# A change to a kernel

A Trainium2 kernel in Tile. Each change is traced through the code before it is run; then its result is given, and at the end why.

## The inputs

From the reference program:

~~~python
D_MODEL = 1024
BATCH = 1
SEQ = 256
DEPTH = 1
MEM_LEN = 256
MLA_NOPE = 128
MLA_ROPE = 64
MLA_V = 128
MLA_HEADS = D_MODEL // MLA_V
MLA_KV_RANK = 256
GLA_HEADS = 4
GLA_DK = D_MODEL // 2 // GLA_HEADS
GLA_DV = D_MODEL // GLA_HEADS
GLA_GATE_RANK = 16
GLA_GATE_NORMALIZER = 16.0
GLA_CHUNK = 64
MEM_HEADS = 4
MEM_DQK = 64
MEM_DV = D_MODEL // MEM_HEADS
N_BRANCHES = 3
D_FF = 4 * D_MODEL
ATTN_BLOCK = 128
ROPE_THETA = 10000.0
EPS = 1e-6
IN_SPLITS = (
    MLA_HEADS * (MLA_NOPE + MLA_ROPE),
    MLA_KV_RANK,
    MLA_ROPE,
    GLA_HEADS * GLA_DK,
    GLA_HEADS * GLA_DK,
    GLA_HEADS * GLA_DV,
    GLA_GATE_RANK,
    GLA_HEADS * GLA_DV,
    MEM_HEADS * MEM_DQK,
    N_BRANCHES * D_MODEL,
)
D_IN = sum(IN_SPLITS)
GRID_W = 64
CTX_LEN = 256
HEAD_DIM = 64
A_HEADS = 8
A_KV_HEADS = 2
A_GROUPS = A_HEADS // A_KV_HEADS
B_HEADS = 8
B_KV_HEADS = 2
B_GROUPS = B_HEADS // B_KV_HEADS
WINDOW = 128
BLOCK = 128
D_FF_2 = 2816
CONV_WIDTH = 3
LN_EPS = 1e-5
N_MOD = 6
def setup_inputs(seed=0):
    out = dict(first_inputs(seed))
    for name, value in second_inputs(seed + 1).items():
        if name != "x":
            out[name + "_2"] = value
    return out
def setup_inputs(seed=0):
    import zlib
    import numpy as np
    out = dict(_drawn_inputs(seed))
    spreads = {}
    factors = {'g_mix': 4.041,
     'b_gate': 8.0,
     'g_ckv': 8.0,
     'g_q_nope': 8.0,
     'g_k_nope': 8.0,
     'g_q_rope': 8.0,
     'g_k_rope': 8.0,
     'b_gla_gate': 8.0,
     'g_gla_out': 8.0,
     'g_mem': 8.0,
     'g_q_mem': 8.0,
     'g_k_mem': 8.0,
     'g_ffn': 3.334,
     'ctx_2': 8.0,
     'c_ctx_2': 6.141,
     'b_mod_2': 5.738,
     'b_in_2': 8.0,
     'attn_sink_2': 8.0,
     'q_norm_g_2': 8.0,
     'k_norm_g_2': 8.0,
     'w_branch_b_2': 2.958,
     'ln1_b_2': 2.876,
     'conv_b_2': 8.0,
     'ln2_b_2': 2.85}
    for name, (base, spread) in spreads.items():
        noise = np.random.default_rng([zlib.crc32(name.encode()), seed]).standard_normal(out[name].shape)
        drawn = base * np.exp(spread * noise) if base else spread * noise
        out[name] = jnp.asarray(drawn.astype(out[name].dtype))
    for name, factor in factors.items():
        out[name] = (out[name] * factor).astype(out[name].dtype)
    return out
~~~

## The kernel

This version passes the check below. Parts that the changes do not touch are left out, as marked.

~~~python
from contextlib import ExitStack
import numpy as np
import concourse.bass as bass
import concourse.tile as tile
from concourse import mybir
from concourse._compat import with_exitstack
F32 = mybir.dt.float32
F32R = mybir.dt.float32r
BF16 = mybir.dt.bfloat16
I32 = mybir.dt.int32
U8 = mybir.dt.uint8
AF = mybir.ActivationFunctionType
ALU = mybir.AluOpType
AX = mybir.AxisListType
PSUM = bass.MemoryType.PSUM
D = 1024
T = 256
KT = D // 128
EPS = 1e-6
LN_EPS = 1e-5
ALPHA = 2.0 ** 0.25
NEG = -1e30
LEVELS = (1, 2, 4, 8, 16, 32, 64, 128)
N_FF2 = 22
HALF = 1024
MODP = 4.0
MOD_ORDER = (0, 1, 3, 4, 2, 5)
def _slots(*fields):
    out, n = {}, 0
    for name, w in fields:
        out[name] = (n, n + w)
        n += w
    return out, n
VEC, NVEC = _slots(
# ... lines 35 to 37 left out
ROW, NROW = _slots(("gq_rope", 64), ("gk_rope", 64), ("qn2", 64), ("kn2", 64), ("sink", 8))
CST, NCST = _slots(("ident", 128), ("causal", 128), ("up", 128), ("lo", 128), ("inv", 32), ("ax", 256))
CAUSAL, UP, LO = 0, 1, 2
class Line:
    def __init__(self, gen, t):
        self.gen, self.t, self.done = gen, t, False
class Order:
    def __init__(self, nc):
        self.e = {"PE": 0.0, "A": 0.0, "V": 0.0, "G": 0.0}
        self.cur = Line(None, 0.0)
        self.lines = []
        self.raw = {"A": nc.scalar, "V": nc.vector, "G": nc.gpsimd}
    def charge(self, eng, us):
        start = max(self.e[eng], self.cur.t)
        self.e[eng] = self.cur.t = start + us
    def spawn(self, gen, t=None):
        line = Line(gen, self.e["PE"] if t is None else t)
        self.lines.append(line)
        return line
    def advance(self, line):
        prev, self.cur = self.cur, line
        try:
            next(line.gen)
        except StopIteration:
            line.done = True
            self.lines.remove(line)
        self.cur = prev
    def poll(self):
        while True:
            now = self.e["PE"]
            line = next((x for x in self.lines if x.t <= now), None)
            if line is None:
                return
            self.advance(line)
    def step(self):
        if not self.lines:
            return False
        line = min(self.lines, key=lambda x: x.t)
        self.e["PE"] = max(self.e["PE"], line.t)
        self.advance(line)
        return True
class Engine:
    def __init__(self, order, name):
        self.order, self.name, self.eng = order, name, order.raw[name]
    def __getattr__(self, op):
        f = getattr(self.eng, op)
        name, order = self.name, self.order
        def call(*args, **kw):
            o = kw.get("out", args[0] if args else None)
            n = 1
            for w in o.shape[1:]:
                n *= w
            if op in ("reduce_max", "reduce_sum", "bn_stats"):
                src = kw.get("in_", args[1] if len(args) > 1 else o)
                n = 1
                for w in src.shape[1:]:
                    n *= w
            if name == "A":
                us = 0.2 + 0.00085 * n + (0.1 if kw.get("accum_out") is not None else 0)
            elif name == "V":
                us = 0.15 + 0.00106 * n
            elif kw.get("op") == ALU.pow:
                us = 0.15 + 0.18 * n
            elif op == "tensor_tensor":
# ... lines 102 to 109 left out
def kernel_body(ctx: ExitStack, tc: tile.TileContext, d, out):
    nc = tc.nc
    SY = nc.sync
    od = Order(nc)
    V, A, G = Engine(od, "V"), Engine(od, "A"), Engine(od, "G")
    const = ctx.enter_context(tc.tile_pool(name="const", bufs=1))
    wp = ctx.enter_context(tc.tile_pool(name="wp", bufs=3))
    big = ctx.enter_context(tc.tile_pool(name="big", bufs=8))
    midp = ctx.enter_context(tc.tile_pool(name="midp", bufs=8))
    t5p = ctx.enter_context(tc.tile_pool(name="t5p", bufs=15))
    tmp = ctx.enter_context(tc.tile_pool(name="tmp", bufs=24))
    psp = ctx.enter_context(tc.tile_pool(name="psp", bufs=1, space=PSUM))
    uid = [0]
    def nm(s):
        uid[0] += 1
        return f"{s}_{uid[0]}"
    banks = [psp.tile([128, 512], F32, tag=f"ps{i}", name=f"ps{i}") for i in range(8)]
    bank_free = {i: 0.0 for i in range(8)}
    bank_of = {}
    def bank():
        if not bank_free:
            return None
        i = min(bank_free, key=bank_free.get)
        t = bank_free.pop(i)
        od.cur.t = max(od.cur.t, t)
        bank_of[id(banks[i])] = i
        return banks[i]
    def free(*bs):
        for b in bs:
            bank_free[bank_of.pop(id(b))] = od.cur.t
    def n_free():
        return sum(t <= od.e["PE"] + 0.2 for t in bank_free.values())
    def until(cond):
        while not cond():
            od.cur.t = max(od.cur.t, od.e["PE"]) + 0.2
            yield
    def sm(w, name="s"):
        if w > 32:
            return t5p.tile([128, 512], F32, tag="C", name=nm(name))[:, :w]
        return tmp.tile([128, 32], F32, tag="s", name=nm(name))[:, :w]
    def t5(dt=F32, name="t5"):
        return t5p.tile([128, 512], dt, tag="C", name=nm(name))
    def mid(dt=F32, name="mid"):
        return midp.tile([128, 1024], dt, tag="B", name=nm(name))
    def bigt(dt=F32, name="big"):
        return big.tile([128, 2048], dt, tag="A", name=nm(name))
    def two(t):
        return t.rearrange("p (t v) -> p t v", t=2)
    def k_t(t):
        return t.rearrange("p (k t) -> p k t", t=T)
    def act3():
        return k_t(bigt(F32R, "ah")), k_t(bigt(F32R, "al"))
    def tok(t):
        return slice(t * 128, (t + 1) * 128)
    def mm(o, lhsT, rhs, start, stop):
        nc.tensor.matmul(o, lhsT=lhsT, rhs=rhs, start=start, stop=stop)
        n = 1
        for w in rhs.shape[1:]:
            n *= w
        if rhs.dtype == F32R:
            us = 0.00042 * n
        elif rhs.dtype == BF16:
            us = 0.00045 * n
        else:
            us = max(0.11, 0.00168 * n) * {32: 0.27, 64: 0.53}.get(lhsT.shape[-1], 1.0)
        od.charge("PE", us)
    def mm3(o, lh, ll, rh, rl, start, stop):
        mm(o, lh, rh, start, False)
        mm(o, lh, rl, False, False)
        mm(o, ll, rh, False, stop)
    def tp(o, src):
        nc.tensor.transpose(o, src, ident)
        od.charge("PE", 0.109)
    chunks = []
    st = {}
    def sub_engine(t):
        if st.get("calm") or max(od.e["V"], t) + 1.2 <= max(od.e["G"], t) + 2.7:
            return V
        return G
    class Stream:
        def __init__(self):
            self.raws, self.n_dma, self.n_split, self.n_next, self.split, self.t_dma = {}, 0, 0, 0, {}, 3.0
        def dma(self, upto):
            while self.n_dma < min(upto, len(chunks)):
                c = self.n_dma
                src, n = chunks[c][:2]
                raw = wp.tile([128, 2 * HALF], F32, tag="raw", name=nm("raw"))
                SY.dma_start(out=raw[:, :2 * n], in_=src)
                self.t_dma = max(self.t_dma, od.e["PE"]) + 2.8 * n / HALF
                self.raws[c] = (raw, self.t_dma)
                self.n_dma += 1
        def ahead(self, upto):
            while self.n_split < min(upto, 2 * len(chunks)):
                c, i = divmod(self.n_split, 2)
                n = chunks[c][1]
                raw, t = self.raws[c]
                src = raw[:, i * n:(i + 1) * n]
                h = wp.tile([128, HALF], F32R, tag="wh", name=nm("wh"))
                l = wp.tile([128, HALF], F32R, tag="wl", name=nm("wl"))
                prev, od.cur = od.cur, Line(None, t)
                if len(chunks[c]) > 2:
                    sub_engine(t).tensor_tensor(out=src, in0=src, in1=chunks[c][2](), op=ALU.mult)
                if od.e["A"] <= od.e["V"] + 0.8:
                    A.copy(h[:, :n], src)
                else:
                    V.tensor_copy(h[:, :n], src)
                sub_engine(od.cur.t).tensor_tensor(
                    out=l[:, :n], in0=src, in1=h[:, :n].bitcast(F32), op=ALU.subtract)
                self.split[self.n_split] = (h[:, :n], l[:, :n], od.cur.t)
                od.cur = prev
                if i == 1:
                    self.raws.pop(c)
                self.n_split += 1
                self.dma((self.n_split // 2) + 3)
        def next(self):
            i = self.n_next
            self.n_next += 1
            self.ahead(i + 3)
            h, l, t = self.split.pop(i)
            od.cur.t = max(od.cur.t, t)
            return h, l
        def take(self, n):
            i = self.n_next
            self.ahead(i + n)
            self.n_next += n
            return [self.split.pop(i + k) for k in range(n)]
    ws = Stream()
    lines = {}
    def track(key, line):
        lines.setdefault(key, []).append(line)
    def u_fm(x, post, key=None, nk=KT, quantum=2):
        while n_free() < 1:
            yield "wait"
        xh, xl = st[x]
        ps = bank()
        for c in range(2):
            h, l = ws.next()
            wh, wl = (a.rearrange("p (k c) -> p k c", k=nk) for a in (h, l))
            o = ps[:, c * 256:(c + 1) * 256]
            for k in range(nk):
                mm3(o, wh[:, k, :], wl[:, k, :], xh[:, k, :], xl[:, k, :], k == 0, k == nk - 1)
                if k % quantum == quantum - 1:
                    yield
        track(key, od.spawn(post(ps)))
    def u_tm(nh, n, x, post, key=None, nk=KT):
        while n_free() < 2:
            yield "wait"
        xh, xl = st[x]
        ps = [bank(), bank()]
        per = nk // nh
        for i in range(nh):
            h, l = ws.next()
            wh, wl = (a.rearrange("p (k c) -> p k c", k=per) for a in (h, l))
            for t in range(2):
                for k in range(per):
                    kk = i * per + k
                    o = ps[t][:, :n]
                    mm(o, xh[:, kk, tok(t)], wh[:, k, :], kk == 0, False)
                    mm(o, xh[:, kk, tok(t)], wl[:, k, :], False, False)
                    mm(o, xl[:, kk, tok(t)], wh[:, k, :], False, kk == nk - 1)
                    yield
                if i == nh - 1:
                    track(key, od.spawn(post(ps[t], t)))
    def u_out(ks, nk, xs):
# ... lines 274 to 277 left out
        ps = st["po"]
        for k in ks:
            h, l = ws.next()
            xh, xl = xs(k)
            for t in range(2):
                for c in range(2):
                    o = ps[t * 2 + c]
                    cc = slice(c * 512, (c + 1) * 512)
                    mm(o, xh[:, tok(t)], h[:, cc], k == 0, False)
                    mm(o, xh[:, tok(t)], l[:, cc], False, False)
                    mm(o, xl[:, tok(t)], h[:, cc], False, k == nk - 1)
                    yield
    def u_out_last(ks, nk, xs, post, key):
        ps = st["po"]
        hs = ws.take(len(ks))
        for t in range(2):
            for i, k in enumerate(ks):
                h, l, ready_t = hs[i]
                xh, xl = xs(k)
                od.cur.t = max(od.cur.t, ready_t)
                for c in range(2):
                    o = ps[t * 2 + c]
                    cc = slice(c * 512, (c + 1) * 512)
                    mm(o, xh[:, tok(t)], h[:, cc], k == 0, False)
                    mm(o, xh[:, tok(t)], l[:, cc], False, False)
                    mm(o, xl[:, tok(t)], h[:, cc], False, k == nk - 1)
                    yield
                if t == 1:
                    ws.ahead(ws.n_next + i + 1)
            track(key, od.spawn(post(t, ps)))
    def u_tm_first(n, x, post, key):
        while n_free() < 2:
            yield "wait"
        xh, xl = st[x]
        ps = [bank(), bank()]
        hs = ws.take(3)
        per = KT // 4
        for t, first in ((0, True), (1, True), (0, False), (1, False)):
            while not (x, t) in st:
                yield "wait"
            if t == 0 and not first:
                hs = [ws.next() + (0.0,)]
            for i, (h, l, ready_t) in enumerate(hs):
                od.cur.t = max(od.cur.t, ready_t)
                wh, wl = (a.rearrange("p (k c) -> p k c", k=per) for a in (h, l))
                for k in range(per):
                    kk = (i if first else 3) * per + k
                    o = ps[t][:, :n]
                    mm(o, xh[:, kk, tok(t)], wh[:, k, :], kk == 0, False)
                    mm(o, xh[:, kk, tok(t)], wl[:, k, :], False, False)
                    mm(o, xl[:, kk, tok(t)], wh[:, k, :], False, kk == KT - 1)
                    yield
                if t == 1 and first:
                    ws.ahead(ws.n_next + i + 1)
            if not first:
                track(key, od.spawn(post(ps[t], t)))
    def need(*lines):
        while not all(x.done for x in lines):
            yield "wait"
    def run(main):
        line = Line(main, 0.0)
# ... lines 339 to 352 left out
    vec = const.tile([128, NVEC], F32, name="vec")
    row = const.tile([128, NROW], F32, name="row")
    cst = const.tile([128, NCST], F32, name="cst")
    lmask = const.tile([128, 8, 128], U8, name="lmask")
    def vc(name, i=0, n=1):
        a = VEC[name][0] + i
        return vec[:, a:a + n]
    def rw(name):
        return row[:, ROW[name][0]:ROW[name][1]]
    def cs(name):
        return cst[:, CST[name][0]:CST[name][1]]
    ident = cs("ident")
    neghalf = const.tile([128, 16], F32, name="neghalf")
    one = const.tile([128, 1], F32, name="one")
    identb = const.tile([128, 128], BF16, name="identb")
    maskb = const.tile([128, 3, 128], BF16, name="maskb")
    def rstd_of(ss, n, eps, scale):
        v = sm(n, "rv")
        G.tensor_scalar(out=v, in0=ss, scalar1=scale, scalar2=eps, op0=ALU.mult, op1=ALU.add)
        r = sm(n, "rr")
        G.tensor_tensor(out=r, in0=v, in1=neghalf[:, :n], op=ALU.pow)
        return r
    def split_act(src, hi, lo):
        A.copy(hi, src)
        V.tensor_tensor(out=lo, in0=src, in1=hi.bitcast(F32), op=ALU.subtract)
    def bc(ap, n):
        return ap.unsqueeze(2).to_broadcast([128, ap.shape[1], n])
    def heads(ap, w=64):
        return ap.rearrange("p (n w) -> p n w", w=w)
    def rms_rows(src, g_row, dst):
        ss = sm(1, "ss")
        A.activation(out=dst, in_=src, func=AF.Square, accum_out=ss)
        yield
        r = rstd_of(ss, 1, EPS, 1.0 / D)
        yield
        V.scalar_tensor_tensor(out=dst, in0=src, scalar=r, in1=g_row, op0=ALU.mult, op1=ALU.mult)
        yield
    def tm_to_fm(s, t, xh, xl, scale=None, bias=None, nk=KT):
        for k0 in range(0, nk, 4):
            m = min(4, nk - k0)
            yield from until(lambda: n_free() >= 1)
            ps = bank()
            for k in range(m):
                tp(ps[:, k * 128:(k + 1) * 128], s[:, (k0 + k) * 128:(k0 + k + 1) * 128])
            yield
            if scale is None:
                f = ps[:, :m * 128]
            else:
                f = t5(name="tf")
                for k in range(m):
                    kk = slice(k * 128, (k + 1) * 128)
                    if k % 2 or bias is None:
                        A.activation(out=f[:, kk], in_=ps[:, kk], func=AF.Identity, scale=scale(k0 + k),
                                     bias=bias(k0 + k) if bias else 0.0)
                    else:
                        V.tensor_scalar(out=f[:, kk], in0=ps[:, kk], scalar1=scale(k0 + k), scalar2=bias(k0 + k),
                                        op0=ALU.mult, op1=ALU.add)
            fv = f[:, :m * 128].rearrange("p (k t) -> p k t", k=m)
            split_act(fv, xh[:, k0:k0 + m, tok(t)], xl[:, k0:k0 + m, tok(t)])
            free(ps)
            yield
    def rope(src, n, ctab, stab, half, dst):
        w = n * 64
        a, b = sm(w if w > 32 else 64, "ra"), sm(w if w > 32 else 64, "rb")
        E2 = G if n > 2 else V
        V.tensor_tensor(out=heads(a), in0=heads(src), in1=ctab.unsqueeze(1).to_broadcast([128, n, 64]), op=ALU.mult)
        E2.tensor_tensor(out=heads(b), in0=heads(src), in1=stab.unsqueeze(1).to_broadcast([128, n, 64]), op=ALU.mult)
        yield
        def v(x):
            return x.rearrange("p (m two f) -> p m two f", two=2, f=half)
        av, bv, ov = v(a), v(b), v(dst)
        V.tensor_tensor(out=ov[:, :, 0, :], in0=av[:, :, 0, :], in1=bv[:, :, 1, :], op=ALU.subtract)
        V.tensor_tensor(out=ov[:, :, 1, :], in0=av[:, :, 1, :], in1=bv[:, :, 0, :], op=ALU.add)
        yield
    def head_rms(src, n, w, dst):
        sq = sm(n * w, "sq")
        A.activation(out=sq, in_=src, func=AF.Square)
        yield
        ss = sm(n, "hs")
        V.reduce_sum(ss, heads(sq, w), axis=AX.X)
        yield
        r = rstd_of(ss, n, EPS, 1.0 / w)
        yield
        V.tensor_tensor(out=heads(dst, w), in0=heads(src, w), in1=bc(r, w), op=ALU.mult)
    def to_T(src, dst, t, scale=None):
        n = src.shape[1] // 128
        yield from until(lambda: n_free() >= 1)
        pt = bank()
        for i in range(n):
            tp(pt[:, i * 128:(i + 1) * 128], src[:, i * 128:(i + 1) * 128])
        yield
        pv = pt[:, :n * 128].rearrange("p (i t) -> p i t", i=n)
        if scale is None:
            A.copy(dst[:, :, tok(t)], pv)
        else:
            A.activation(out=dst[:, :, tok(t)], in_=pv, func=AF.Identity, scale=scale)
        free(pt)
    def copy_out(dst):
        def post(ps, t):
            A.copy(dst(t), ps)
            free(ps)
            yield
        return post
    tabs = {}
    def load_small():
        SY.dma_start(out=vec, in_=d["vec"])
        SY.dma_start(out=row, in_=d["row"])
# ... lines 460 to 472 left out
        def chain(t):
            y = mid(name="xs")
            yield from rms_rows(x_t[t], gmix, y)
            yield from tm_to_fm(y, t, hh, hl)
        return [od.spawn(chain(t), 4.0) for t in range(2)]
    def rope_tables():
        C1, C2, C3 = 6.28125, 0.0019340515136718750, 1.2556659146778925e-06
        pos_i = const.tile([128, 2], I32, name="pos_i")
        nc.gpsimd.dma_start(out=pos_i, in_=d["pos"])
        V.tensor_copy(identb, ident)
        V.tensor_copy(maskb.rearrange("p a b -> p (a b)"), cst[:, CST["causal"][0]:CST["lo"][1]])
        pos = const.tile([128, 2], F32, name="pos")
        V.tensor_copy(pos, pos_i)
        ang = const.tile([128, 2, 32], F32, name="ang")
        for t in range(2):
            V.tensor_scalar(out=ang[:, t, :], in0=cs("inv"), scalar1=pos[:, t:t + 1], scalar2=None, op0=ALU.mult)
        kk_ = const.tile([128, 2, 32], F32, name="kk_")
        V.tensor_scalar(out=kk_, in0=ang, scalar1=float(1.0 / (2 * np.pi)), scalar2=None, op0=ALU.mult)
        V.tensor_scalar(out=kk_, in0=kk_, scalar1=12582912.0, scalar2=None, op0=ALU.add)
        V.tensor_scalar(out=kk_, in0=kk_, scalar1=-12582912.0, scalar2=None, op0=ALU.add)
        for cc in (C1, C2, C3):
            V.scalar_tensor_tensor(out=ang, in0=kk_, scalar=-cc, in1=ang, op0=ALU.mult, op1=ALU.add)
        V.tensor_scalar(out=ang, in0=ang, scalar1=3.141592, scalar2=-3.141592, op0=ALU.min, op1=ALU.max)
        yield
        sin1 = const.tile([128, 2, 32], F32, name="sin1")
        cos1 = const.tile([128, 2, 32], F32, name="cos1")
        A.activation(out=sin1, in_=ang, func=AF.Sin)
        A.activation(out=cos1, in_=ang, func=AF.Sin, scale=0.5)
        yield
        V.tensor_tensor(out=cos1, in0=cos1, in1=cos1, op=ALU.mult)
        V.tensor_scalar(out=cos1, in0=cos1, scalar1=-2.0, scalar2=1.0, op0=ALU.mult, op1=ALU.add)
        for which, tb in (("c", cos1), ("s", sin1)):
            for q, g in (("q", "gq_rope"), ("k", "gk_rope")):
                o = const.tile([128, 2, 64], F32, name=f"tab_{q}_{which}")
# ... lines 507 to 512 left out
        for i, which in enumerate(("c", "s")):
            tabs["a", which] = ax[:, i]
            for q, g in (("q2", "qn2"), ("k2", "kn2")):
                o = const.tile([128, 2, 64], F32, name=f"tab_{q}_{which}")
                V.tensor_tensor(out=o, in0=ax[:, i], in1=rw(g).unsqueeze(1).to_broadcast([128, 2, 64]), op=ALU.mult)
                tabs[q, which] = o
        bgh = const.tile([128, 24], F32, name="bgh")
        V.tensor_scalar(out=bgh, in0=vc("b_gate", 0, 24), scalar1=0.5, scalar2=None, op0=ALU.mult)
        bg2 = const.tile([128, 16], F32, name="bg2")
        V.tensor_scalar(out=bg2, in0=vc("b_g2", 0, 16), scalar1=0.5, scalar2=None, op0=ALU.mult)
        ggh = const.tile([128, 2], F32, name="ggh")
        V.tensor_scalar(out=ggh, in0=vc("g_gla", 0, 2), scalar1=0.5, scalar2=None, op0=ALU.mult)
        st["bgh"], st["bg2"], st["ggh"] = bgh, bg2, ggh
        cT = const.tile([128, 8, 2], F32, name="cT")
        G.memset(ones, 1.0)
        for i, name in enumerate(("c", "cc")):
            th = sm(8, "cth")
            A.activation(out=th, in_=vc(name, 0, 8), func=AF.Tanh, scale=0.5)
            V.scalar_tensor_tensor(out=th, in0=th, scalar=1.0, in1=vc(name, 0, 8), op0=ALU.add, op1=ALU.mult)
            V.tensor_scalar(out=cT[:, :, i], in0=th, scalar1=0.5, scalar2=None, op0=ALU.mult)
        st["cv"] = cT
    mod = const.tile([128, 48, 2], F32, name="mod")
    ones = const.tile([128, 128], F32, name="ones")
    def mod_worker():
        steps = [(m, k) for m in MOD_ORDER for k in range(8)]
        raws, at = {}, {}
        def load(i):
            if i < len(steps):
                m, k = steps[i]
                raws[i] = wp.tile([128, 1024], F32, tag="rawm", name=nm("rawm"), bufs=2)
                at[i] = max(od.cur.t, od.e["A"]) + 4.0
                nc.scalar.dma_start(out=raws[i], in_=d["w_mod"][m, k])
        load(0)
        od.cur.t += 4.0
        yield
        for i, (m, k) in enumerate(steps):
            load(i + 1)
            yield from until(lambda: od.cur.t >= at[i])
            yield from until(lambda: od.e["V"] <= od.e["PE"] + (0.2 if m not in st["urgent"] else 2.0))
            if k == 0:
                if m == 2:
                    yield from until(lambda: "ffn1" in st)
                accs = [wp.tile([128, 1024], F32, tag="macc", name=nm("macc"), bufs=2) for _ in range(2 if m < 2 else 1)]
            src = raws.pop(i)
            for v, acc in enumerate(accs):
                c = st["cv"][:, k, v:v + 1]
                if k == 0:
                    V.tensor_scalar(out=acc, in0=src, scalar1=c, scalar2=None, op0=ALU.mult)
                else:
                    V.scalar_tensor_tensor(out=acc, in0=src, scalar=c, in1=acc, op0=ALU.mult, op1=ALU.add)
            od.cur.t = max(od.cur.t, od.e["PE"]) + 1.0
            yield
            if k == 7:
                track(("mod", m), od.spawn(mod_post(m, accs), max(od.cur.t, od.e["V"]) + MODP))
    def mod_post(m, accs):
        if m in (2, 5):
            if "gate_r" not in st:
                st["gate_r"] = two(bigt(name="gate_r"))
            gb = mid(name="gb")
            nc.gpsimd.dma_start(out=gb, in_=d["b_mod_rows"][m // 3])
            for g in range(2):
                yield from until(lambda: n_free() >= 1)
                cc = slice(g * 512, (g + 1) * 512)
                pg = bank()
                mm(pg, ones, accs[0][:, cc], True, True)
                yield
                V.tensor_tensor(out=st["gate_r"][:, m // 3, cc], in0=pg, in1=gb[:, cc], op=ALU.add)
                free(pg)
            return
        yield from until(lambda: n_free() >= 1)
        ps = bank()
        n = 0
        for acc in accs:
            for g in range(2):
                mm(ps[32 * n:32 * n + 32, :], ones[:, 0:32], acc[:, g * 512:(g + 1) * 512], True, True)
                n += 1
        yield
        rows = t5(name="mrow")
        A.copy(rows[:32 * n], ps[:32 * n])
        free(ps)
        yield
        yield from until(lambda: n_free() >= 1)
        pt = bank()
        for i in range(4):
            nc.tensor.transpose(pt[:, i * 128:i * 128 + 32 * n], rows[:32 * n, i * 128:(i + 1) * 128], ident[:32 * n, :32 * n])
            od.charge("PE", 0.109)
        yield
        for v in range(len(accs)):
            for g in range(2):
                f = m * 8 + g * 4
                src = pt.rearrange("p (i q r) -> p i q r", i=4, q=4)[:, :, 2 * v + g, 0]
                V.tensor_tensor(out=mod[:, f:f + 4, v], in0=src, in1=vc("b_mod", f, 4), op=ALU.add)
        free(pt)
        if m in (1, 4):
            V.tensor_scalar(out=mod[:, m * 8:m * 8 + 8, :len(accs)], in0=mod[:, m * 8:m * 8 + 8, :len(accs)],
                            scalar1=1.0, scalar2=None, op0=ALU.add)
        if m == 4:
            sc2 = const.tile([128, 8], F32, name="sc2")
            V.tensor_tensor(out=sc2, in0=vc("ln1_g", 0, 8), in1=mod[:, 32:40, 0], op=ALU.mult)
            sh2 = const.tile([128, 8], F32, name="sh2")
            V.tensor_tensor(out=sh2, in0=vc("ln1_b", 0, 8), in1=mod[:, 32:40, 0], op=ALU.mult)
            V.tensor_tensor(out=sh2, in0=sh2, in1=mod[:, 24:32, 0], op=ALU.add)
            st["sc2"], st["sh2"] = sc2, sh2
    def p_odd(ps, t):
# ... lines 617 to 626 left out
        junk = sm(256, "oj")
        A.activation(out=junk, in_=od_[:, 0:256], func=AF.Square, accum_out=ss[:, 0:1])
        A.activation(out=junk[:, :64], in_=od_[:, 256:320], func=AF.Square, scale=2.0, accum_out=ss[:, 1:2])
        yield
        r = rstd_of(ss, 2, EPS, 1.0 / 256)
        yield
        cn = sm(256, "cn")
        V.tensor_scalar(out=cn, in0=od_[:, 0:256], scalar1=r[:, 0:1], scalar2=None, op0=ALU.mult)
        V.tensor_scalar(out=od_[:, 256:320], in0=od_[:, 256:320], scalar1=r[:, 1:2], scalar2=None, op0=ALU.mult)
# ... lines 636 to 652 left out
    def p_norm_T(dst, w, scale, key):
        def post(ps, t):
            n = dst().shape[1] * 128 // w
            s = sm(n * w, "qs")
            A.copy(s, ps[:, :n * w])
            free(ps)
            yield
            yield from head_rms(s, n, w, s)
            yield
            yield from to_T(s, dst(), t, scale=scale)
        return post
    def p_qpe(ps, t):
        s = t5(name="qs")
        A.copy(s, ps)
        free(ps)
        yield
        yield from head_rms(s, 8, 64, s)
        yield
        qr = t5(name="qr")
        yield from rope(s, 8, tabs["q", "c"][:, t, :], tabs["q", "s"][:, t, :], 32, qr)
        yield from to_T(qr, st["qpT"], t)
    def p_km(ps, t):
# ... lines 675 to 686 left out
        for e in range(2):
            q = slice(e * 64, (e + 1) * 64)
            A.activation(out=kzv[q, :, e, tok(t)], in_=pt[q, 0:256].rearrange("p (i t) -> p i t", i=2),
                         func=AF.Identity, scale=vc("g_k_mem")[q, :])
        free(pt)
    def p_sr(g):
        def post(ps, t):
            th = t5(name="th")
            A.activation(out=th, in_=ps, func=AF.Tanh, scale=0.5)
            yield
            V.scalar_tensor_tensor(out=st["sr"][:, t, g * 512:(g + 1) * 512], in0=th, scalar=1.0, in1=ps,
                                   op0=ALU.add, op1=ALU.mult)
            free(ps)
        return post
    def p_qkg(dst, i, scale):
        def post(ps):
            A.activation(out=dst()[:, 2 * i:2 * i + 2, :].rearrange("p a t -> p (a t)"), in_=ps, func=AF.Copy, scale=scale)
            free(ps)
            yield
        return post
    def softmax(views, groups, scale, outs):
# ... lines 708 to 713 left out
        V.tensor_scalar(out=nmx, in0=mx, scalar1=-scale, scalar2=None, op0=ALU.mult)
        yield
        o = 0
        for v, g, p in zip(views, groups, outs):
            for i in range(g):
                A.activation(out=p[:, i, :], in_=v[:, i, :], func=AF.Exp, scale=scale, bias=nmx[:, o:o + 1],
                             accum_out=sums[:, o:o + 1])
                o += 1
# ... lines 722 to 730 left out
    def c_mla(hp):
# ... lines 732 to 759 left out
        for e in range(2):
            h = 2 * hp + e
            o = po[:, e * 256:(e + 1) * 256]
            hv = slice(h * 128, (h + 1) * 128)
            mm(o, vml[:, 0, hv], pT0[:, e * 256:(e + 1) * 256], True, False)
            mm(o[:, 128:256], vml[:, 1, hv], pT1[:, e * 128:(e + 1) * 128], False, True)
# ... lines 766 to 768 left out
    def c_mem(h):
# ... lines 770 to 774 left out
        p = t5(name="pm")
        pv = heads(p, 256)
        yield from softmax([heads(s, 256)], [2], 0.125, [pv])
        free(s)
        yield from until(lambda: n_free() >= 2)
        pt, po = bank(), bank()
        for j in range(2):
            for t in range(2):
                tp(pt[:, j * 256 + t * 128:j * 256 + (t + 1) * 128], pv[:, t, tok(j)])
        yield
        pT = t5(name="pTm")
# ... lines 786 to 795 left out
    def c_la():
# ... lines 797 to 813 left out
        for t in range(2):
# ... lines 815 to 823 left out
            yield
            A.activation(out=na, in_=na, func=AF.Exp)
            A.activation(out=na, in_=na, func=AF.Ln, bias=one)
            yield
            V.scalar_tensor_tensor(out=z, in0=z, scalar=0.0, in1=na, op0=ALU.min, op1=ALU.subtract)
            yield
            split_act(z, lah[:, t, :], lal[:, t, :])
    def c_gla(h):
        hs = slice(h * 128, (h + 1) * 128)
        lah, lal = st["la"]
        qg, kg, vg, sr = st["qg"], st["kg"], st["vg"], st["sr"]
        eE = bigt(name="eE").rearrange("p (l t) -> p l t", l=8)
        for t in range(2):
            for c in range(2):
# ... lines 838 to 843 left out
                A.activation(out=eE[:, 4 * c:4 * c + 4, tok(t)],
                             in_=e_ps.rearrange("p (l t) -> p l t", l=4), func=AF.Exp, scale=1.0 / 16.0)
                free(e_ps)
        yield
        xk = bigt(name="xk").rearrange("p (l t) -> p l t", l=8)
        xq = eE
        for l0 in (0, 4):
            ll = slice(l0, l0 + 4)
            G.tensor_tensor(out=xk[:, ll, :], in0=eE[:, ll, :], in1=kg[:, h, :].unsqueeze(1).to_broadcast([128, 4, T]), op=ALU.mult)
            V.tensor_tensor(out=xq[:, ll, :], in0=eE[:, ll, :], in1=qg[:, h, :].unsqueeze(1).to_broadcast([128, 4, T]), op=ALU.mult)
        AT = sm(384, "AT")
# ... lines 855 to 878 left out
        yield
        hv = slice(h * 256, (h + 1) * 256)
        mm(o[:, 0:256], AT[:, 0:128], vg[:, 0, hv], True, True)
        mm(o[:, 256:512], AT[:, 256:384], vg[:, 0, hv], True, False)
# ... lines 883 to 886 left out
        for t in range(2):
            A.activation(out=junk[:, t * 256:(t + 1) * 256], in_=o[:, t * 256:(t + 1) * 256], func=AF.Square,
                         accum_out=ss[:, t:t + 1])
        yield
        r = rstd_of(ss, 2, EPS, 1.0 / 256)
        yield
        yield from until(lambda: ready(("sr", h // 2)))
        for t in range(2):
            V.scalar_tensor_tensor(out=sr[:, t, hv], in0=o[:, t * 256:(t + 1) * 256], scalar=r[:, t:t + 1],
                                   in1=sr[:, t, hv], op0=ALU.mult, op1=ALU.mult)
        free(o)
    def tanh_gate(ps, g, f0, bias):
        for c in range(2):
            A.activation(out=g[:, c * 256:(c + 1) * 256], in_=ps[:, c * 256:(c + 1) * 256], func=AF.Tanh,
                         scale=0.5, bias=bias[:, f0 + c:f0 + c + 1])
    def p_gate02(b, j):
        def post(ps):
            g = t5(name="gate")
            tanh_gate(ps, g, b * 8 + j * 2, st["bgh"])
            free(ps)
            yield
            o = st["omla" if b == 0 else "omem"][:, 2 * j:2 * j + 2, :].rearrange("p h t -> p (h t)")
            V.scalar_tensor_tensor(out=o, in0=g, scalar=1.0, in1=o, op0=ALU.add, op1=ALU.mult)
            st["g", b, j] = True
        return post
    def p_gate1(j):
        def post(ps):
            g = t5(name="gate")
            st["g1", j] = g
            tanh_gate(ps, g, 8 + j * 2, st["bgh"])
            free(ps)
            yield
        return post
    def c_y(j):
# ... lines 921 to 931 left out
        V.tensor_tensor(out=y, in0=y, in1=o, op=ALU.add)
        yield
        u = st.pop(("g1", j))
        V.scalar_tensor_tensor(out=u, in0=u, scalar=1.0, in1=pt, op0=ALU.add, op1=ALU.mult)
        free(pt)
        for c in range(2):
            cc = slice(c * 256, (c + 1) * 256)
            V.scalar_tensor_tensor(out=y[:, cc], in0=u[:, cc], scalar=st["ggh"][:, c:c + 1], in1=y[:, cc],
                                   op0=ALU.mult, op1=ALU.add)
        yield
        yv = k_t(y)
        jj = slice(2 * j, 2 * j + 2)
        A.activation(out=yh[:, jj, :], in_=yv, func=AF.Copy, scale=0.5)
        yield
        V.scalar_tensor_tensor(out=yl[:, jj, :], in0=yv, scalar=0.5, in1=yh[:, jj, :].bitcast(F32),
                               op0=ALU.mult, op1=ALU.subtract)
    def c_x1(t, po):
        x1, g_row = st["x1"], st["gffn"]
        for c in range(2):
            cc = slice(c * 512, (c + 1) * 512)
            V.tensor_tensor(out=x1[:, t, cc], in0=st["x_in"][t][:, cc], in1=po[t * 2 + c], op=ALU.add)
        free(po[t * 2], po[t * 2 + 1])
        yield
        y = mid(name="x1s")
        yield from rms_rows(x1[:, t, :], g_row, y)
        yield from tm_to_fm(y, t, *st["h2"])
    def p_up(i):
        def post(ps):
            r = t5(name="r")
            A.activation(out=r, in_=ps, func=AF.Relu)
            free(ps)
            yield
            s = t5(name="s")
            V.tensor_tensor(out=s, in0=r, in1=r, op=ALU.mult)
            yield
            fh, fl = k_t(t5(F32R, "fh")), k_t(t5(F32R, "fl"))
            split_act(k_t(s), fh, fl)
            st["f", i] = (fh, fl)
        return post
    def c_x2(t, po):
        x2, x1 = st["x2"], st["x1"]
        for c in range(2):
            cc = slice(c * 512, (c + 1) * 512)
            V.tensor_tensor(out=x2[:, t, cc], in0=x1[:, t, cc], in1=po[t * 2 + c], op=ALU.add)
        free(po[t * 2], po[t * 2 + 1])
        yield
        yield from tm_to_fm(x2[:, t, :], t, *st["u"], scale=lambda k: mod[:, 8 + k, 0:1], bias=lambda k: mod[:, k, 0:1])
        st["u", t] = True
# ... lines 980 to 1083 left out
        V.reduce_max(mx, s, axis=AX.X)
# ... lines 1085 to 1092 left out
        A.activation(out=p, in_=s, func=AF.Exp, scale=0.125, bias=nmx, accum_out=sums)
# ... lines 1094 to 1108 left out
        pv = pt.rearrange("p (j n) -> p j n", j=4)
# ... lines 1110 to 1144 left out
    def p_gate2(br, j):
        def post(ps):
            g = t5(name="gate")
            st["g2", br, j] = g
            tanh_gate(ps, g, br * 8 + j * 2, st["bg2"])
            free(ps)
            yield
        return post
# ... lines 1153 to 1182 left out
        V.bn_aggr(out=mv, in_=stt)
# ... lines 1184 to 1230 left out
    def c_out(t, po):
        xr, mean, r = yield from layer_stats(po, t, st["x3"])
        for c in range(2):
            cc = slice(c * 512, (c + 1) * 512)
            V.scalar_tensor_tensor(out=xr[:, cc], in0=xr[:, cc], scalar=mean, in1=st["lnr"][2][:, cc],
                                   op0=ALU.subtract, op1=ALU.mult)
            V.scalar_tensor_tensor(out=xr[:, cc], in0=xr[:, cc], scalar=r, in1=st["lnr"][3][:, cc],
                                   op0=ALU.mult, op1=ALU.add)
            SY.dma_start(out=out[tok(t), cc], in_=xr[:, cc])
    plan = []
    expect = {}
    def add(unit, *srcs, key=None, n=0):
        expect[key] = expect.get(key, 0) + n
        plan.append(unit)
        chunks.extend(srcs)
    def call(f):
        def g():
            f()
            return
            yield
        plan.append(g)
    def wait_for(*keys):
        def g():
            while not ready(*keys):
                yield "wait"
        plan.append(g)
    def ready(*keys):
        return all(len(lines.get(key, ())) >= max(1, expect.get(key, 0)) and all(x.done for x in lines[key]) for key in keys)
    def wait_until(cond):
        def g():
            while not cond():
                yield "wait"
        plan.append(g)
    def add_tm(src, i, x, post, key, mods=0):
        add(lambda: u_tm(4, 512, x, post, key), (src[2 * i], HALF), (src[2 * i + 1], HALF), key=key, n=2)
    def add_fm(src, x, post, key):
        add(lambda: u_fm(x, post, key), (src, HALF), key=key, n=1)
# ... lines 1268 to 1276 left out
        def chain(t):
            y = mid(name="ms")
            yield from rms_rows(m_t[t], gm, y)
            yield from tm_to_fm(y, t, *st["mem"])
# ... lines 1281 to 1286 left out
    def start_q():
        st["qT"] = k_t(bigt(name="qT"))
        st["qpT"] = k_t(mid(name="qpT"))
# ... lines 1290 to 1295 left out
    def start_vm():
        st["vmm"] = two(bigt(name="vmm"))
# ... lines 1298 to 1300 left out
    def mem_worker(w):
        yield from until(lambda: ready("qm", "km", "vm"))
        for h in range(w, 4, 2):
            yield from c_mem(h)
    def start_mem_attn():
        st["omem"] = k_t(bigt(name="omem"))
        for w in range(2):
            track("omem", od.spawn(mem_worker(w)))
# ... lines 1309 to 1311 left out
    def start_kv():
        st["kT"] = k_t(bigt(name="kT"))
        st["vml"] = two(bigt(name="vml"))
# ... lines 1315 to 1320 left out
        add(lambda post=post: u_tm(1, 512, "ck", post, "kv", nk=2), *([(d["w_ukv"][g // 2], HALF)] if g % 2 == 0 else []),
            key="kv", n=2)
    def mla_worker(w):
        yield from until(lambda: ready("q", "kv", "odd"))
        for hp in range(w, 4, 2):
            yield from c_mla(hp)
    def start_mla():
        st["omla"] = k_t(bigt(name="omla"))
        for w in range(2):
            track("omla", od.spawn(mla_worker(w)))
    call(start_mla)
    def start_g():
        st["qg"], st["kg"] = k_t(mid(name="qg")), k_t(mid(name="kg"))
# ... lines 1334 to 1337 left out
    def start_vg():
        st["vg"] = two(bigt(name="vg"))
        track("la", od.spawn(c_la()))
# ... lines 1341 to 1344 left out
    def gla_worker():
        yield from until(lambda: ready("la", "qkg", "vg", "omla"))
        for h in range(4):
            track(("on", h), od.spawn(c_gla(h)))
            yield from until(lambda: ready(("on", h)))
    def start_gla():
        st["sr"] = two(bigt(name="sr"))
        od.spawn(gla_worker())
# ... lines 1353 to 1360 left out
    def y_worker(j):
        yield from until(lambda: ready(("on", j), ("g", j)))
        yield from c_y(j)
    def start_y():
        for j in range(4):
            track(("y", j), od.spawn(y_worker(j)))
        st["ctxT"] = [k_t(mid(name="ctxT")) for _ in range(2)]
        for i in range(2):
            nc.gpsimd.dma_start(out=st["ctxT"][i], in_=d["ctxT"][:, i * 1024:(i + 1) * 1024].rearrange("p (k t) -> p k t", t=T))
    call(start_y)
    def xs_y(k):
        return st["y"][0][:, k, :], st["y"][1][:, k, :]
    def start_ctx():
        track("ctx", od.spawn(c_ctx()))
    for i in range(4):
        wait_for(("y", i))
        if i == 3:
            wait_for(("mod", 0), ("mod", 1))
            call(start_ctx)
        srcs = [(d["w_o"][i], HALF)]
# ... lines 1381 to 1383 left out
                def start_x1():
                    st["x1"] = two(bigt(name="x1"))
                    st["x_in"] = [mid(name="x_in") for _ in range(2)]
                    for t in range(2):
                        nc.gpsimd.dma_start(out=st["x_in"][t], in_=d["x"][tok(t), :])
                    st["gffn"] = mid(name="gffn")
                    nc.gpsimd.dma_start(out=st["gffn"], in_=d["g_rows"][2])
                    st["b_qkv"] = [t5(name="b_qkv") for _ in range(3)]
                    for i in range(3):
                        nc.gpsimd.dma_start(out=st["b_qkv"][i], in_=d["b_qkv"][:, i * 512:(i + 1) * 512])
                call(start_x1)
        else:
            def start_h2():
                st["h2"] = act3()
# ... lines 1398 to 1409 left out
    def start_u():
        st["x2"] = two(bigt(name="x2"))
        st["u"] = act3()
# ... lines 1413 to 1417 left out
    def start_q2():
        st["o2"] = [(k_t(mid(F32R, "oh")), k_t(mid(F32R, "ol"))) for _ in range(2)]
        st["pT"], st["o_done"] = {}, [0, 0]
        st["o_heads"] = set()
# ... lines 1422 to 1424 left out
    def go(br):
        yield from until(lambda: ready("kv2", "ctxkv", ("q2a", "q2b")[br]))
        st["go", br] = True
    def start_attn2():
        od.spawn(go(0))
        od.spawn(go(1))
        for w in range(6):
            track("attn2", od.spawn(attn2(order, w, 6)))
# ... lines 1433 to 1439 left out
        def fix(br=br):
            st["o", br] = st["o2"][br]
# ... lines 1442 to 1445 left out
    def xs_m(k):
        return st["m"][0][:, k, :], st["m"][1][:, k, :]
    def start_v():
        st["v"] = act3()
        st["x3"] = two(bigt(name="x3"))
        st["lnr"] = [mid(name="lnr") for _ in range(4)]
        for i in range(4):
            nc.gpsimd.dma_start(out=st["lnr"][i], in_=d["lnr"][:, i, :])
# ... lines 1454 to 1462 left out
    def gate5():
        return st["gate_r"][:, 1, :]
    def xs_f2(k):
        return tuple(a[:, k % 2, :] for a in st["f2", k // 2])
# ... lines 1467 to 1494 left out
    def first_splits():
        ws.ahead(2)
        yield
# ... lines 1498 to 1500 left out
    def mods():
        yield from until(lambda: ready("tables"))
        yield from mod_worker()
    od.spawn(mods(), 30.0)
    def main():
        yield from need(*pro)
        for u in plan:
            yield from u()
    run(main())
def _kc(w, cols):
    k = w.shape[0] // 128
    return np.ascontiguousarray(w[:, cols].reshape(k, 128, len(cols)).transpose(1, 0, 2).reshape(128, -1))
def _fm(w, cols):
    k, c = w.shape[0] // 128, len(cols) // 128
    return np.ascontiguousarray(w[:, cols].reshape(k, 128, c, 128).transpose(1, 2, 0, 3).reshape(128, -1))
def _tm(w, cols, parts):
    k = w.shape[0] // 128
    a = w[:, cols].reshape(parts, k // parts, 128, len(cols)).transpose(0, 2, 1, 3)
    return np.ascontiguousarray(a.reshape(parts, 128, -1))
def _rows(w, per):
    k, n = w.shape
    return np.ascontiguousarray(w.reshape(k // 128 // per, per, 128, n).transpose(0, 2, 1, 3).reshape(-1, 128, per * n))
def _col(v):
    return v.reshape(-1, 128).T
def _constants():
    c = np.zeros((128, NCST), np.float32)
    def put(name, a):
        c[:, CST[name][0]:CST[name][1]] = a
# ... lines 1529 to 1544 left out
    tl = []
# ... lines 1546 to 1553 left out
def _layout(i):
# ... lines 1555 to 1558 left out
    vec = np.zeros((128, NVEC), np.float32)
    def pv(name, v):
        vec[:, VEC[name][0]:VEC[name][1]] = v
    for name, src in (("g_ckv", "g_ckv"),
# ... lines 1563 to 1567 left out
    pv("g_q_mem", np.tile(i["g_q_mem"][0], 2)[:, None])
    pv("g_k_mem", np.tile(i["g_k_mem"][0], 2)[:, None])
# ... lines 1570 to 1632 left out
def kernel(**inputs):
# ... lines 1634 to 1638 left out
    for name, v in host.items():
        v = np.ascontiguousarray(v)
        arrays[f"in_{name}"] = v
        d[name] = nc.dram_tensor(f"in_{name}", v.shape, mybir.dt.from_np(v.dtype), kind="ExternalInput").ap()
    out = nc.dram_tensor("out_0", (T, D), F32, kind="ExternalOutput").ap()
# ... lines 1644 to 1649 left out
~~~

## The check

Each version is built for the chip and then run in the instruction-level simulator with its race detector on. The run must end, and the outputs must be finite and agree with the reference within bounds. A version can fail by a data race, a semaphore race, a deadlock, NaN or inf, wrong values, a read of memory that it has not written, or a refusal by the build. The simulator fills memory that was never written with NaN and refuses most reads of bytes that still belong to an earlier tile. Tile gives a tile its slot at its first write; tiles of one tag take their slots in the order in which the code first writes them, while other ready work may be reordered; a deadlock over slots is found when the kernel is built.

## Change 1, to the kernel above

~~~diff
--- before.py
+++ after.py
@@ -204,8 +204,9 @@
                 n = chunks[c][1]
                 raw, t = self.raws[c]
                 src = raw[:, i * n:(i + 1) * n]
-                h = wp.tile([128, HALF], F32R, tag="wh", name=nm("wh"))
-                l = wp.tile([128, HALF], F32R, tag="wl", name=nm("wl"))
+                th, tl, bufs = ("rawm", "macc", 2) if st.get("spare") and self.n_split % 5 > 2 else ("wh", "wl", 3)
+                h = wp.tile([128, HALF], F32R, tag=th, name=nm("wh"), bufs=bufs)
+                l = wp.tile([128, HALF], F32R, tag=tl, name=nm("wl"), bufs=bufs)
                 prev, od.cur = od.cur, Line(None, t)
                 if len(chunks[c]) > 2:
                     sub_engine(t).tensor_tensor(out=src, in0=src, in1=chunks[c][2](), op=ALU.mult)
@@ -224,7 +225,7 @@
         def next(self):
             i = self.n_next
             self.n_next += 1
-            self.ahead(i + 3)
+            self.ahead(i + (5 if st.get("spare") else 3))
             h, l, t = self.split.pop(i)
             od.cur.t = max(od.cur.t, t)
             return h, l
@@ -395,20 +396,18 @@
             for k in range(m):
                 tp(ps[:, k * 128:(k + 1) * 128], s[:, (k0 + k) * 128:(k0 + k + 1) * 128])
             yield
+            pv = ps[:, :m * 128].rearrange("p (k t) -> p k t", k=m)
+            hi, lo = xh[:, k0:k0 + m, tok(t)], xl[:, k0:k0 + m, tok(t)]
             if scale is None:
-                f = ps[:, :m * 128]
+                split_act(pv, hi, lo)
             else:
-                f = t5(name="tf")
+                fv = t5(name="tf")[:, :m * 128].rearrange("p (k t) -> p k t", k=m)
                 for k in range(m):
-                    kk = slice(k * 128, (k + 1) * 128)
-                    if k % 2 or bias is None:
-                        A.activation(out=f[:, kk], in_=ps[:, kk], func=AF.Identity, scale=scale(k0 + k),
-                                     bias=bias(k0 + k) if bias else 0.0)
-                    else:
-                        V.tensor_scalar(out=f[:, kk], in0=ps[:, kk], scalar1=scale(k0 + k), scalar2=bias(k0 + k),
-                                        op0=ALU.mult, op1=ALU.add)
-            fv = f[:, :m * 128].rearrange("p (k t) -> p k t", k=m)
-            split_act(fv, xh[:, k0:k0 + m, tok(t)], xl[:, k0:k0 + m, tok(t)])
+                    A.activation(out=hi[:, k, :], in_=pv[:, k, :], func=AF.Identity, scale=scale(k0 + k),
+                                 bias=bias(k0 + k) if bias else 0.0)
+                    V.tensor_scalar(out=fv[:, k, :], in0=pv[:, k, :], scalar1=scale(k0 + k),
+                                    scalar2=bias(k0 + k) if bias else 0.0, op0=ALU.mult, op1=ALU.add)
+                V.tensor_tensor(out=lo, in0=fv, in1=hi.bitcast(F32), op=ALU.subtract)
             free(ps)
             yield
     def rope(src, n, ctab, stab, half, dst):
@@ -552,6 +551,9 @@
             if k == 0:
                 if m == 2:
                     yield from until(lambda: "ffn1" in st)
+                back = i // 8 - (1 if m < 2 or MOD_ORDER[i // 8 - 1] < 2 else 2)
+                if back >= 0:
+                    yield from until(lambda: ready(("mod", MOD_ORDER[back])))
                 accs = [wp.tile([128, 1024], F32, tag="macc", name=nm("macc"), bufs=2) for _ in range(2 if m < 2 else 1)]
             src = raws.pop(i)
             for v, acc in enumerate(accs):
@@ -564,6 +566,8 @@
             yield
             if k == 7:
                 track(("mod", m), od.spawn(mod_post(m, accs), max(od.cur.t, od.e["V"]) + MODP))
+        yield from until(lambda: ready(*(("mod", m) for m in range(6))))
+        st["spare"] = True
     def mod_post(m, accs):
         if m in (2, 5):
             if "gate_r" not in st:
~~~

### Trace

1. Hunks in order.
- `ahead`: with `st["spare"]` set and `n_split % 5 > 2`, `h` and `l` (F32R, [128, 1024]) take tags `rawm` and `macc` (bufs 2) instead of `wh` and `wl` (bufs 3).
- `next`: lookahead `i + 5` instead of `i + 3` once spare.
- `tm_to_fm`: the unscaled path calls `split_act(pv, hi, lo)`. In the scaled path, per k, ACT writes `hi[:, k, :]` and DVE writes `fv[:, k, :]`, both from PSUM tile `ps`; then `lo = fv - hi`.
- `mod_worker`: a wait on an earlier `("mod", ·)` before allocating `accs` (tag `macc`).
- End of `mod_worker`: a wait for all six mods, then `st["spare"] = True`.

2. Space. `HALF` = 1024, so F32R `h` is 4096 B per partition, as are the F32 `rawm` and `macc` tiles. The new tiles pass `bufs=2` for those tags, matching `mod_worker`, and 3 for `wh`/`wl`, the pool's value. No slot grows.

3. The `back` wait. `MOD_ORDER = (0, 1, 3, 4, 2, 5)`, g = i // 8.
- g=0, m=0: back = -1, no wait.
- g=1, m=1: back = 0, waits mod 0.
- g=2, m=3: previous entry 1 < 2, back = 1, waits mod 1.
- g=3, m=4: back = 1.
- g=4, m=2: previous entry 4, back = 2, waits mod 3.
- g=5, m=5: back = 3, waits mod 4.

The `macc` tiles in order are 0a, 0b, 1a, 1b, 3, 4, 2, 5. With two slots each tile needs the one two places back released: 1a and 1b need mod 0, 3 and 4 need mod 1, 2 needs 3, 5 needs 4. The waits match, so the reading matmuls in `mod_post` are traced before the next first write.

4. Can those waits loop for ever while tracing? `track(("mod", m), ...)` runs at k == 7 of the earlier group, before the wait. `mod_post` needs only `n_free() >= 1`. `ready` demands `max(1, expect.get(key, 0))` lines, and no printed `add` uses a mod key, so one finished line meets it. `until` advances the clock and yields each round, so other lines progress. Banks held by `st["po"]` number four of eight, which leaves room for `mod_post`.

5. Are `rawm` and `macc` free when spare turns on? The last `raws.pop(i)` and its DVE reads are traced at i = 47. The last `mm(pg, ones, accs[0][:, cc], ...)` reads are traced before `ready` holds for all six mods. All earlier tiles of both tags have every access traced, and nothing else printed allocates them afterwards.

6. Slots in steady state. `next()` for index i traces splits up to i+4 before the matmuls of split i are traced, so i..i+4 are live, and i-1 has been fully traced (`u_fm`, `u_tm` and `u_out` finish one half before the next `ws.next()`). Any five consecutive indices hold residues 0 to 4 once: three on `wh`/`wl` (3 slots), two on `rawm`/`macc` (2 slots). For i = 10: 10, 11, 12 on `wh`, 13 and 14 on spare. For i = 11: 15 takes the slot of 10, whose matmuls are all traced. It fits exactly.

7. Slots at the switch. Splits made before spare are all `wh`/`wl`, whatever their residue. Before the switch, `next()` for index i-1 ran `ahead(i + 2)`, so splits i and i+1 exist on `wh`. The first spare `next()` for i runs `ahead(i + 5)` and creates i+2, i+3, i+4.
- i%5 = 0: new residues 2, 3, 4; `wh` live 3. Fits.
- i%5 = 1: new 3, 4, 0; `wh` live 3. Fits.
- i%5 = 2: i, i+1 have residues 2, 3; new 4, 0, 1; `wh` live 4.
- i%5 = 3: old residues 3, 4; new 0, 1, 2; `wh` live 5.
- i%5 = 4: old 4, 0; new 1, 2, 3; `wh` live 4.

In three phases of five the count exceeds 3 slots.

8. Does the excess deadlock? Case i%5 = 3: the writes `A.copy(h[:, :n], src)` of splits i+3 and i+4 are traced before the matmuls of i and i+1 that release their slots. Those matmuls need `h`, `l` of i and i+1, written earlier in tag order, plus activations `st[x]` and a bank. A slot is given at the first write, so the late copies likely sit back while the matmuls are scheduled. `raw` tiles: `self.dma((self.n_split // 2) + 3)` allocates chunk c+3 after both halves of c are traced; its slot waits on those splits, which wait on matmuls of older splits, never on a newer chunk. By data, no tile earlier in a tag's write order waits on a later one, so the overflow is likely a stall. The phase depends on `run` and plan lines that are left out.

9. `take` after spare. `u_out_last` calls `ws.take(len(ks))`, then `ws.ahead(ws.n_next + i + 1)` only after t == 1 of item i. If `next()` already split four ahead, these calls are partly no-ops. With n ≤ 3 taken and three ahead the window slides as items finish, and stays within five consecutive live indices. `u_tm_first` takes 3 by the same pattern. `len(ks)` is left out.

10. `tm_to_fm`, unscaled. `pv` is the same view as the old `fv` of `ps[:, :m*128]`, and `hi`, `lo` are the same slices. Identical instructions.

11. `tm_to_fm`, scaled, PSUM. ACT and DVE now both read `pv[:, k, :]` in one bank. The Trainium skill, PSUM — Partial Sum Buffer, states that a ScalarE read together with a VectorE read on one bank × quadrant collides. Both accesses go through the single tile `banks[i]`, and Tile's bank tracking serializes two engines on one bank within a tile. `free(ps)` comes after all reads are traced. Each DVE op has one PSUM input; its `scale` and `bias` pointers are F32 columns in SBUF, same dtype; a missing bias becomes immediate 0.0.

12. Writers and dtype. `hi[:, k, :]` is written for all k < m by ACT before `hi.bitcast(F32)` is read; `fv[:, k, :]` likewise by DVE before the subtract. Shapes [128, m, 128] agree. An activation with F32R output is legal by the engine path: `c_y` has `A.activation(out=yh[...], func=AF.Copy, scale=0.5)` into an `act3` tile; Identity with pointer operands differs only in inputs. The subtract's two SBUF inputs both start at partition 0.

13. Values. The Trainium skill, ScalarE: Activation LUTs, gives scale and bias as one fused multiply-add, so `hi` may differ from a rounding of `fv` by an fp32 ulp before the F32R rounding. `lo = fv - hi` uses the stored `hi`, so hi + lo still reproduces `fv`.

14. Weighing. No certain fault appears. The leading risk is the slot overflow on `wh`/`wl` at the switch, a build deadlock only if the delayed copy closed a cycle; step 8 finds none. The riskiest new access is the first F32R write into `macc`/`rawm` slots, closed by `yield from until(lambda: ready(*(("mod", m) for m in range(6))))`. The version is expected to pass.

Verdict before the run: it passes the check (chance of passing: 70 in 100).

### Result

The version passed the check.

## Why change 1 passed

A near version deadlocked:

~~~text
DeadlockException: Deadlock detected!
Tile raw_231_1193 (needed by I-1194, InstDMACopy from kernel.py::197) is waiting for a slot of tag 'raw' of pool 'wp' (bufs=3); all of that tag's slots are held by raw_173_946, raw_191_1014, raw_198_1061.
Tile macc_207_1103 (needed by I-1105, InstTensorScalarPtr from kernel.py::105) is waiting for a slot of tag 'macc' of pool 'wp' (bufs=2); all of that tag's slots are held by macc_108_591, macc_109_592.
Tile rawm_209_1117 (needed by I-1118, InstDMACopy from kernel.py::543) is waiting for a slot of tag 'rawm' of pool 'wp' (bufs=2); all of that tag's slots are held by rawm_192_1028, rawm_205_1094.
[cut]
~~~

From that version to this one:

~~~diff
--- before.py
+++ after.py
@@ -552,4 +552,7 @@
                 if m == 2:
                     yield from until(lambda: "ffn1" in st)
+                back = i // 8 - (1 if m < 2 or MOD_ORDER[i // 8 - 1] < 2 else 2)
+                if back >= 0:
+                    yield from until(lambda: ready(("mod", MOD_ORDER[back])))
                 accs = [wp.tile([128, 1024], F32, tag="macc", name=nm("macc"), bufs=2) for _ in range(2 if m < 2 else 1)]
             src = raws.pop(i)
~~~

The fragile place is tag `macc` (`bufs=2`). Mods 0 and 1 each take two accumulators, so mod 0 fills both slots. They come free only after the matmuls in `mod_post` have read `accs`, and `mod_post` is spawned late (`+ MODP`) and waits for `n_free() >= 1`.

The line `yield from until(lambda: ready(("mod", MOD_ORDER[back])))` holds each group's first write until the holder of its slots is fully traced; `back` runs -1, 0, 1, 1, 2, 3.

Without it, macc_207_1103 (I-1105, likely `V.tensor_scalar(out=acc, ...)` at k == 0 of mod 1) waits on macc_108_591 and macc_109_592, likely mod 0's pair. `rawm` backs up because only those DVE writes consume it. `raw` is stuck too, so the weight stream is likely in the cycle; the link back to `mod_post` is cut from the message.

The rule comes from the check and the message: a tile gets its slot at its first write, in code order per tag, and a releasing read that depends on work behind that write deadlocks the build. The original kernel had the same allocation without the wait; likely only its traced timing put `mod_post` early enough, and the changed instruction mix moved that (not run).

The trace in hindsight. Step 3 decided it: its `back` values and `macc` slot pairs recount correctly and name the wait that the near version lacks. Step 14 ranked the `wh`/`wl` overflow first instead.

The pass settles steps 7 and 8 for this build's switch phase only; the other phases are not run. It also settles the F32R Identity write (step 12) for the build and the shared-bank reads (step 11) for the race detector, not for the chip.

Steps 4, 8 and 9 rested on left-out lines (`run`, the plan, `u_out`, `len(ks)`); step 12 assumed `yh` is an `act3` tile, which is not printed.

To carry over. When a change shifts the traced order of a generator-scheduled Tile kernel, check every tag whose slots are all held by one group: the reads that release them should be traced before the next group's first write by an explicit wait, not by estimated timing.
